# A change to a kernel

A Trainium2 kernel in raw Bass. Each change is traced through the code before it is run; then its result is given, and at the end why.

## The inputs

From the reference program:

~~~python
D_MODEL = 2048
BATCH = 1
SEQ = 256
DEPTH = 1
BRANCH_WIDTH = 1024
N_BRANCHES = 3
BLOCK_Q = 128
NORM_EPS = 1e-6
DA_HEADS = 8
DA_HEAD_DIM = 64
DA_V_DIM = 2 * DA_HEAD_DIM
ML_HEADS = 4
ML_QK_DIM = 128
ML_V_DIM = 256
ML_CONV = 4
ML_CHUNK = 64
ML_QK_WIDTH = 2 * ML_HEADS * ML_QK_DIM
DSA_HEADS = 8
DSA_LATENT = 256
DSA_V_DIM = 128
IDX_HEADS = 16
IDX_DIM = 64
IDX_TOPK_MAX = 256
IN_SPLITS = (
    DA_HEADS * 2 * DA_HEAD_DIM,
    DA_HEADS * 2 * DA_HEAD_DIM,
    DA_HEADS * DA_V_DIM,
    BRANCH_WIDTH,
    ML_QK_WIDTH,
    ML_HEADS * ML_V_DIM,
    2 * ML_HEADS,
    BRANCH_WIDTH,
    BRANCH_WIDTH,
    DSA_HEADS * DSA_LATENT,
    DSA_LATENT,
    IDX_HEADS * IDX_DIM,
    IDX_DIM,
    IDX_HEADS,
    BRANCH_WIDTH,
    N_BRANCHES * D_MODEL,
)
N_IN = sum(IN_SPLITS)
kernel_name = "hybrid_diffattn_mlstm_dsa_gated"
_drawn_inputs = setup_inputs
def setup_inputs(seed: int = 0) -> dict:
    key = jax.random.key(seed)
    ks = jax.random.split(key, 16)
    nrm = jax.random.normal
    f32 = jnp.float32
    x = nrm(ks[0], (BATCH, SEQ, D_MODEL), f32)
    pre_norm_g = 1.0 + 0.02 * nrm(ks[1], (DEPTH, D_MODEL), f32)
    w_in = nrm(ks[2], (DEPTH, D_MODEL, N_IN), f32) * (D_MODEL ** -0.5)
    da_lambda = 0.1 * nrm(ks[3], (DEPTH, 4, DA_HEAD_DIM), f32)
    da_norm_g = 1.0 + 0.02 * nrm(ks[4], (DEPTH, DA_V_DIM), f32)
    ml_conv_w = nrm(ks[5], (DEPTH, ML_CONV, ML_QK_WIDTH), f32) * (ML_CONV ** -0.5)
    ml_conv_b = 0.02 * nrm(ks[6], (DEPTH, ML_QK_WIDTH), f32)
    base = jnp.stack([jnp.zeros((ML_HEADS,), f32), jnp.linspace(3.0, 6.0, ML_HEADS, dtype=f32)])
    ml_gate_b = base[None] + 0.1 * nrm(ks[7], (DEPTH, 2, ML_HEADS), f32)
    ml_norm_g = 1.0 + 0.02 * nrm(ks[8], (DEPTH, ML_V_DIM), f32)
    dsa_kv_norm_g = 1.0 + 0.02 * nrm(ks[9], (DEPTH, DSA_LATENT), f32)
    dsa_ik_norm_g = 1.0 + 0.02 * nrm(ks[10], (DEPTH, IDX_DIM), f32)
    dsa_w_uv = nrm(ks[11], (DEPTH, DSA_HEADS, DSA_LATENT, DSA_V_DIM), f32) * (DSA_LATENT ** -0.5)
    w_branch = nrm(ks[12], (DEPTH, N_BRANCHES, BRANCH_WIDTH, D_MODEL), f32) * (BRANCH_WIDTH ** -0.5)
    w_out = nrm(ks[13], (DEPTH, D_MODEL, D_MODEL), f32) * (D_MODEL ** -0.5)
    post_norm_g = 1.0 + 0.02 * nrm(ks[14], (DEPTH, D_MODEL), f32)
    return {"x": x, "pre_norm_g": pre_norm_g, "w_in": w_in, "da_lambda": da_lambda,
            "da_norm_g": da_norm_g, "ml_conv_w": ml_conv_w, "ml_conv_b": ml_conv_b,
            "ml_gate_b": ml_gate_b, "ml_norm_g": ml_norm_g, "dsa_kv_norm_g": dsa_kv_norm_g,
            "dsa_ik_norm_g": dsa_ik_norm_g, "dsa_w_uv": dsa_w_uv, "w_branch": w_branch,
            "w_out": w_out, "post_norm_g": post_norm_g}
def setup_inputs(seed=0):
    import zlib
    import numpy as np
    out = dict(_drawn_inputs(seed))
    spreads = {}
    factors = {'da_lambda': 8.0,
     'da_norm_g': 4.81,
     'ml_conv_b': 8.0,
     'ml_norm_g': 7.666,
     'dsa_kv_norm_g': 8.0,
     'dsa_ik_norm_g': 3.815,
     'post_norm_g': 3.942}
    for name, (base, spread) in spreads.items():
        noise = np.random.default_rng([zlib.crc32(name.encode()), seed]).standard_normal(out[name].shape)
        drawn = base * np.exp(spread * noise) if base else spread * noise
        out[name] = __import__('jax').numpy.asarray(drawn.astype(out[name].dtype))
    for name, factor in factors.items():
        out[name] = (out[name] * factor).astype(out[name].dtype)
    return out
~~~

## The kernel

This version passes the check below. Parts that the changes do not touch are left out, as marked.

~~~python
import math
from contextlib import ExitStack
import concourse.bass as bass
from concourse import mybir
F32 = mybir.dt.float32
F32R = mybir.dt.float32r
ALU = mybir.AluOpType
ACT = mybir.ActivationFunctionType
AX = mybir.AxisListType
P = 128
D_MODEL = 2048
SEQ = 256
TILES = SEQ // P
KT = D_MODEL // P
WIDTH = 1024
YT = WIDTH // P
BRANCHES = 3
EPS = 1e-6
LAM_INIT = 0.8 - 0.6 * math.exp(0.0)
DA_HEADS, DA_DIM, DA_V = 8, 64, 128
ML_HEADS, ML_QK, ML_V, ML_CONV = 4, 128, 256, 4
DSA_HEADS, DSA_LATENT, DSA_V = 8, 256, 128
IDX_HEADS, IDX_DIM, TOPK = 16, 64, SEQ // 4
COL_A = 0
COL_ML_QKV = 4096
COL_ML_IF = 6144
COL_ML_OZ = 6152
COL_DSA_Q = 8200
COL_DSA_KV = 10248
COL_IQ = 10504
COL_IK = 11528
COL_DSA_Z = 11608
COL_GATES = 12632
KV0, IK0, IW0, IF0, SMALL = 0, 256, 320, 336, 344
X_LOADS = 4
GROUP = 512
UNIT_KT = 2
RING = 4
AHEAD = 4
FULL_UNITS = KT // UNIT_KT
HALF_UNITS = YT // UNIT_KT
IDX_TURNS = 2
MASKED = -1e38
TAKEN = -3e38
class Part:
    def __init__(self, unit0, group0, turns, units, groups):
        self.unit0, self.group0, self.turns, self.units, self.groups = unit0, group0, turns, units, groups
    def unit(self, i, k):
        return i * self.units + (self.unit0 + k)
    def group(self, i, k):
        return i * self.groups + (self.group0 + k)
    def next(self, turns, units, groups):
        return Part(self.unit0 + self.turns * self.units, self.group0 + self.turns * self.groups,
                    turns, units, groups)
EARLY_UNITS = {6: (0,), 7: (1, 2, 3)}
PS = Part(0, 0, 1, FULL_UNITS, 1)
PA = PS.next(4, 2 * FULL_UNITS, 2)
PB = PA.next(4, 2 * FULL_UNITS, 2)
PC = PB.next(4, 2 * FULL_UNITS, 2)
PAIR_UNITS = FULL_UNITS + HALF_UNITS
PP = [PC.next(4, PAIR_UNITS, 2)]
PP.append(PP[0].next(4, PAIR_UNITS, 2))
PP.append(PP[1].next(4, PAIR_UNITS, 2))
PO = PP[2].next(1, 4 * FULL_UNITS, 4)
ALL_UNITS = PO.unit0 + PO.units
def landed_count(part, i, k):
    use = (part.unit0 + k) // RING
    if part is PS and use < 2:
        return 48 * (use + 1)
    return i * (16 * part.units // RING) + (16 * (use - 2) + 96 + 16)
def split_span(part, k):
    n = k + AHEAD
    return SMALL if part is PS and n < FULL_UNITS else GROUP
class Steps:
    def __init__(self, engine, sem):
        self.engine, self.sem, self.base, self.k, self.per, self.i = engine, sem, 0, 0, 0, 0
    def enter(self, i, per):
        self.base, self.i, self.per, self.k = self.base + self.k, i, per, 0
    def leave(self, turns):
        assert self.k == self.per, (self.k, self.per)
        self.base, self.k, self.per, self.i = self.base + turns * self.per, 0, 0, 0
    def step(self, instruction):
        self.k += 1
        instruction.then_inc(self.sem, 1)
        self.engine.wait_ge(self.sem, self.i * self.per + (self.base + self.k))
def build(nc, x, pre_norm_g, w_in, da_lambda, da_norm_g, ml_conv_w, ml_conv_b, ml_gate_b, ml_norm_g,
          dsa_kv_norm_g, dsa_ik_norm_g, dsa_w_uv, w_branch, w_out, post_norm_g, out):
    with ExitStack() as ctx:
        def sb(name, shape, dt=F32):
            return ctx.enter_context(nc.sbuf_tensor(name, shape, dt))
        def sem(name):
            return ctx.enter_context(nc.semaphore(name))
        xhi = sb("xhi", [P, KT, SEQ], F32R)
        xlo = sb("xlo", [P, KT, SEQ], F32R)
# ... lines 95 to 97 left out
        area0 = sb("area0", [P, TILES, 4096])
# ... lines 99 to 101 left out
        mixed = sb("mixed", [P, TILES, D_MODEL])
# ... lines 103 to 109 left out
        cols = sb("cols", [P, 56])
# ... lines 111 to 116 left out
        tiny = sb("tiny", [P, 168])
# ... lines 118 to 128 left out
        sso, rstdo = tiny[:, 68:76].rearrange("p (t g) -> p t g", t=TILES), tiny[:, 76:78]
# ... lines 130 to 134 left out
        forget_t = tiny[:, 156:164].rearrange("p (t h) -> p t h", t=TILES)
        conv_h = tiny[:, 132:142].rearrange("p (a j) -> p a j", a=2)
        wait_carrier = tiny[:, 166:167]
        one = tiny[:, 142:143]
        spare = [tiny[:, 143 + n:144 + n] for n in range(10)]
        def view(base, at, *shape):
            n = 1
            for s in shape:
                n *= s
            flat = base[:, at:at + n]
            if len(shape) == 2:
                return flat.rearrange("p (a b) -> p a b", a=shape[0])
            if len(shape) == 3:
                return flat.rearrange("p (a b c) -> p a b c", a=shape[0], b=shape[1])
            return flat
        early = mixed[:, :, :].rearrange("p t n -> p (t n)")
        x_sb = mixed
        turned = area0[:, :, :].rearrange("p t n -> p (t n)")[:, 0:KT * SEQ].rearrange("p (k s) -> p k s", k=KT)
        da_q, da_k, da_v = (view(early, 256 * n, TILES, P) for n in range(3))
        da_qkT = view(early, 768, 2, SEQ)
        da_s = view(early, 1280, 2, 3 * P)
# ... lines 156 to 194 left out
        out_sb = area0[:, :, 0:D_MODEL]
        x_again = area0[:, :, D_MODEL:2 * D_MODEL]
        post_g = area1[:, 0, D_MODEL:2 * D_MODEL]
        stream = [[ctx.enter_context(nc.psum_tensor(f"stream{g}{t}", [P, GROUP], F32)) for t in range(TILES)]
                  for g in range(2)]
        M = [ctx.enter_context(nc.psum_tensor(f"mixer{n}", [P, GROUP], F32)) for n in range(4)]
        banks = [stream[0][0], stream[0][1], stream[1][0], stream[1][1], *M]
        merge_banks = M + stream[PP[2].group0 % 2] + M[0:2]
        def out_pair(g):
            return (PO.group0 + 1 + g) % 2
        x_landed = [sem(f"x_landed{n}") for n in range(X_LOADS)]
        rows_landed = sem("rows_landed")
        consts_landed = sem("consts_landed")
        raw_landed = [sem(f"raw_landed{n}") for n in range(RING)]
        uv_landed = sem("uv_landed")
        end_landed = sem("end_landed")
        stored = sem("stored")
        whi_ready = sem("whi_ready")
        wlo_ready = sem("wlo_ready")
        units_done = sem("units_done")
        banks_free = sem("banks_free")
        masks_ready = sem("masks_ready")
        dve_step, act_step, pool_step = sem("dve_step"), sem("act_step"), sem("pool_step")
        ssx_ready, msx_ready, stdx_ready = sem("ssx_ready"), sem("msx_ready"), sem("stdx_ready")
        cols_turned, cols_ready = sem("cols_turned"), sem("cols_ready")
        rstdx_ready, x_turned, h_ready = sem("rstdx_ready"), sem("x_turned"), sem("h_ready")
        xhi_ready, xlo_ready = sem("xhi_ready"), sem("xlo_ready")
        lam_sum_ready, lam_exp_ready = sem("lam_sum_ready"), sem("lam_exp_ready")
        kv_ms_ready, kv_std_ready, kv_normed = sem("kv_ms_ready"), sem("kv_std_ready"), sem("kv_normed")
# ... lines 224 to 240 left out
        gate_tanh, prod_ready, mixed_added, iw_fetched = (sem("gate_tanh"), sem("prod_ready"), sem("mixed_added"),
                                                          sem("iw_fetched"))
# ... lines 243 to 247 left out
                                                          sem("dsa_ob_ready"))
        dsa_out, dsa_y, dsa_tz = sem("dsa_out"), sem("dsa_y"), sem("dsa_tz")
        merged_psum, merged_hi, merged_lo = sem("merged_psum"), sem("merged_hi"), sem("merged_lo")
        out_copied = sem("out_copied")
        out_ss, out_ms, out_std, y_scaled, y_final = (sem("out_ss"), sem("out_ms"), sem("out_std"), sem("y_scaled"),
                                                     sem("y_final"))
        ROW_OUT = D_MODEL // GROUP
        x_d = x[0].rearrange("(t p) d -> p t d", p=P)
        out_d = out[0].rearrange("(t p) d -> p t d", p=P)
# ... lines 257 to 261 left out
        def _(sp):
            def load_group(units, part, i, k0, source, col, ahead=False, waited=False):
                for u in range(units):
                    k = k0 + u
                    slot = (part.unit0 + k) % RING
                    if not (waited and u == 0):
                        sp.wait_ge(wlo_ready, part.unit(i, k) - RING + 1 + (ahead and u == units - 1))
                    sp.dma_start(raw[:, slot, :, :],
                                 source[:, UNIT_KT * u:UNIT_KT * (u + 1), bass.ds(col, GROUP)]
                                 ).then_inc(raw_landed[slot], 16)
            def load_small(u):
                slot = u % RING
                if u >= RING:
                    sp.wait_ge(wlo_ready, u - RING + 1)
                for at, col, n in ((KV0, COL_DSA_KV, DSA_LATENT), (IK0, COL_IK, IDX_DIM + IDX_HEADS),
                                   (IF0, COL_ML_IF, 2 * ML_HEADS)):
                    sp.dma_start(raw[:, slot, :, at:at + n],
                                 w_in_d[:, UNIT_KT * u:UNIT_KT * (u + 1), col:col + n]
                                 ).then_inc(raw_landed[slot], 16)
# ... lines 281 to 312 left out
            for b in range(BRANCHES):
                if b == 1:
                    sp.wait_ge(yb_ready, ML_HEADS * TILES)
                    sp.dma_start(w_uv, dsa_w_uv[0].rearrange("h (c p) v -> p h c v", p=P)).then_inc(uv_landed, 16)
                with sp.Fori(0, PP[b].turns) as i:
                    load_group(FULL_UNITS, PP[b], i, 0, w_in_d, i * GROUP + (COL_GATES + b * D_MODEL), ahead=True)
                    load_group(HALF_UNITS, PP[b], i, FULL_UNITS, w_branch_d[b], i * GROUP, waited=True)
            sp.wait_ge(y_psum, 8)
            for t in range(TILES):
                sp.dma_start(x_again[:, t, :], x_d[:, t, :]).then_inc(end_landed, 16)
            sp.dma_start(post_g, post_norm_g[0].partition_broadcast(P)).then_inc(end_landed, 16)
            for g in range(ROW_OUT):
                load_group(FULL_UNITS, PO, 0, g * FULL_UNITS, w_out_d, g * GROUP)
            for n in range(TILES * ROW_OUT):
                t, g = n // ROW_OUT, n % ROW_OUT
                sp.wait_ge(y_final, n + 1)
                sp.dma_start(out_d[:, t, g * GROUP:(g + 1) * GROUP],
                             out_sb[:, t, g * GROUP:(g + 1) * GROUP]).then_inc(stored, 16)
            sp.wait_ge(stored, 16 * TILES * ROW_OUT)
        @block.gpsimd
        def _(pool):
            steps = Steps(pool, pool_step)
# ... lines 335 to 346 left out
            nc.gpsimd.affine_select(out=selrow[:, :, :], in_=selrow[:, :, :], compare_op=ALU.not_equal, fill=1.0,
                                    base=0, pattern=[[-1, ML_HEADS], [0, P]], channel_multiplier=1
                                    ).then_inc(masks_ready, 1)
            for b in range(8):
                pool.wait_ge(xhi_ready, b + 1)
                nc.gpsimd.tensor_tensor(xlo[:, 2 * b:2 * b + 2, :], turned[:, 2 * b:2 * b + 2, :],
                                        xhi[:, 2 * b:2 * b + 2, :].bitcast(F32), ALU.subtract).then_inc(xlo_ready, 1)
            pool.wait_ge(banks_free, 4 + 2 * PB.group0)
            pool.wait_ge(consts_landed, 6 * 16)
            def fetch_da(head, parts):
                for n in parts:
                    nc.gpsimd.tensor_copy((da_q, da_k, da_v)[n], area0[:, :, bass.ds(head * P + n * WIDTH, P)]
                                          ).then_inc(da_v_fetched if n == 2 else da_fetched, 1)
            for n, to in enumerate((da_q, da_k)):
                nc.gpsimd.tensor_copy(to, area0[:, :, n * WIDTH:n * WIDTH + P]).then_inc(da_fetched, 1)
            with pool.Fori(0, PB.turns) as i:
                for s in range(2):
# ... lines 364 to 400 left out
            with pool.Fori(0, IDX_TURNS) as i:
                for s in range(4):
                    pool.wait_ge(units_done, PP[0].unit(i, 3 * s))
                    nc.gpsimd.tensor_copy(iq_sb, area0[:, :, bass.ds(i * 512 + (2048 + P * s), P)]
                                          ).then_inc(idx_fetched, 1)
                    pool.wait_ge(idx_added, i * 16 + (4 * s + 1))
                    nc.gpsimd.tensor_copy(iw_pair, small[:, :, bass.ds(i * 8 + (IW0 + 2 * s), 2)]
                                          ).then_inc(iw_fetched, 1)
            with pool.Fori(0, PP[1].turns) as i:
                for s in range(2):
                    h = i * 2 + s
                    pool.wait_ge(units_done, PP[1].unit(i, 6 * s))
                    nc.gpsimd.tensor_copy(dsa_q, area0[:, :, bass.ds(h * DSA_LATENT, DSA_LATENT)]
                                          ).then_inc(dsa_fetched, 1)
            pool.wait_ge(end_landed, 48)
            for n in range(TILES * ROW_OUT):
                t, g = n // ROW_OUT, n % ROW_OUT
                pool.wait_ge(y_scaled, n + 1)
                to = out_sb[:, t, g * GROUP:(g + 1) * GROUP]
                nc.gpsimd.tensor_tensor(to, to, x_again[:, t, g * GROUP:(g + 1) * GROUP], ALU.add).then_inc(y_final, 1)
        @block.scalar
        def _(act):
            def round_unit(part, i, k):
                n = k + AHEAD
                slot = (part.unit0 + n) % RING
                width = SMALL if part is PS and n < FULL_UNITS else GROUP
                act.wait_ge(raw_landed[slot], landed_count(part, i, n))
                if part.unit0 + n >= RING:
                    act.wait_ge(units_done, part.unit(i, n) - RING + 1)
                nc.scalar.activation(whi[:, slot, :, 0:width], raw[:, slot, :, 0:width], ACT.Copy
                                     ).then_inc(whi_ready, 1)
            def take_group(part, i, k_end, bank_pair, to, width=GROUP):
                act.wait_ge(units_done, part.unit(i, k_end))
                for t in range(TILES):
                    nc.scalar.activation(to[t], stream[bank_pair][t][:, 0:width], ACT.Copy, scale=rstdx[:, t:t + 1]
                                         ).then_inc(banks_free, 1)
            act.wait_ge(cols_turned, 1)
            nc.scalar.activation(cols[:, :], M[0][:, 0:56], ACT.Copy).then_inc(cols_ready, 1)
            for b in range(8):
                act.wait_ge(h_ready, 2 * b + 2)
                nc.scalar.activation(xhi[:, 2 * b:2 * b + 2, :], turned[:, 2 * b:2 * b + 2, :], ACT.Copy
                                     ).then_inc(xhi_ready, 1)
                for u in EARLY_UNITS.get(b, ()):
                    round_unit(PS, 0, u - AHEAD)
            for t in range(TILES):
                nc.scalar.activation(area1[:, t, 0:D_MODEL], x_sb[:, t, :], ACT.Square,
                                     accum_out=ssx[:, t:t + 1]).then_inc(ssx_ready, 1)
            act.wait_ge(msx_ready, 1)
            nc.scalar.activation(rstdx, rstdx, ACT.Sqrt).then_inc(stdx_ready, 1)
            for u in range(FULL_UNITS):
                round_unit(PS, 0, u)
            act.wait_ge(rstdx_ready, 2)
            take_group(PS, 0, FULL_UNITS, 0, [small[:, t, :] for t in range(TILES)], SMALL)
            act.wait_ge(lam_sum_ready, 2)
# ... lines 455 to 538 left out
            def gates(part, i, n0):
                act.wait_ge(units_done, part.unit(i, FULL_UNITS))
                act.wait_ge(prod_ready, i * 2 + (2 * n0 + 2))
                for t in range(TILES):
                    nc.scalar.activation(sig[:, t, :], stream[part.group0 % 2][t][:, :], ACT.Tanh,
                                         scale=half_rstdx[:, t:t + 1]).then_inc(gate_tanh, 1)
# ... lines 545 to 566 left out
            def turn_y(n):
                for b in range(4):
                    act.wait_ge(y_psum, 4 * n + b + 1)
                    nc.scalar.activation(yhi[:, 2 * b:2 * b + 2, :], M[b][:, :].rearrange("p (k s) -> p k s", k=2),
                                         ACT.Copy).then_inc(yhi_ready, 1)
            act.wait_ge(units_done, PP[1].unit0)
            turn_y(0)
            with act.Fori(0, PP[1].turns) as i:
                for v in range(PAIR_UNITS):
# ... lines 576 to 598 left out
                    if v == FULL_UNITS - 1:
                        gates(PP[1], i, 4)
            act.wait_ge(units_done, PP[2].unit0)
            turn_y(1)
            with act.Fori(0, PP[2].turns) as i:
                for v in range(PAIR_UNITS):
                    round_unit(PP[2], i, v)
                    if v == FULL_UNITS - 1:
                        gates(PP[2], i, 8)
            for b in range(8):
                act.wait_ge(merged_psum, b + 1)
                nc.scalar.activation(xhi[:, 2 * b:2 * b + 2, :], merge_banks[b][:, :].rearrange("p (k s) -> p k s", k=2),
                                     ACT.Copy).then_inc(merged_hi, 1)
            for g in range(ROW_OUT):
                for u in range(FULL_UNITS):
                    if PO.unit0 + g * FULL_UNITS + u + AHEAD < ALL_UNITS:
                        round_unit(PO, 0, g * FULL_UNITS + u)
                act.wait_ge(units_done, PO.unit0 + (g + 1) * FULL_UNITS)
                pair = stream[out_pair(g)]
                for t in range(TILES):
                    nc.scalar.activation(mixed[:, t, 0:GROUP], pair[t][:, :], ACT.Square,
                                         accum_out=sso[:, t, g:g + 1]).then_inc(out_ss, 1)
                    nc.scalar.activation(out_sb[:, t, g * GROUP:(g + 1) * GROUP], pair[t][:, :], ACT.Copy
                                         ).then_inc(out_copied, 1)
            act.wait_ge(out_ms, 1)
            nc.scalar.activation(rstdo, rstdo, ACT.Sqrt).then_inc(out_std, 1)
        @block.vector
        def _(dve):
            steps = Steps(dve, dve_step)
            def split_unit(part, i, k):
                n = k + AHEAD
                slot = (part.unit0 + n) % RING
                width = SMALL if part is PS and n < FULL_UNITS else GROUP
                dve.wait_ge(whi_ready, part.unit(i, n) + 1)
                nc.vector.tensor_tensor(wlo[:, slot, :, 0:width], raw[:, slot, :, 0:width],
                                        whi[:, slot, :, 0:width].bitcast(F32), ALU.subtract).then_inc(wlo_ready, 1)
            nc.vector.memset(spare[0], 0.0).then_inc(banks_free, 4)
            nc.vector.memset(spare[1], 0.0).then_inc(da_o_out, 1)
# ... lines 637 to 639 left out
            nc.vector.memset(spare[6], 0.0).then_inc(dsa_y, 1)
            nc.vector.memset(spare[7], 0.0).then_inc(gate_tanh, 2)
            nc.vector.memset(spare[8], 0.0).then_inc(prod_ready, 2)
            steps.step(nc.vector.memset(one, 1.0))
            dve.wait_ge(cols_ready, 1)
            for b in range(8):
                dve.wait_ge(x_turned, b + 1)
                for k in range(2 * b, 2 * b + 2):
                    nc.vector.tensor_scalar(turned[:, k, :], banks[b][:, (k % 2) * SEQ:(k % 2 + 1) * SEQ],
                                            cols[:, 40 + k:41 + k], None, ALU.mult).then_inc(h_ready, 1)
                for u in EARLY_UNITS.get(b, ()):
                    split_unit(PS, 0, u - AHEAD)
            dve.wait_ge(ssx_ready, 2)
            nc.vector.tensor_scalar(rstdx, ssx, 1.0 / D_MODEL, EPS, ALU.mult, ALU.add).then_inc(msx_ready, 1)
            dve.wait_ge(stdx_ready, 1)
            nc.vector.reciprocal(rstdx, rstdx).then_inc(rstdx_ready, 1)
            dve.wait_ge(rstdx_ready, 1)
            nc.vector.tensor_scalar(half_rstdx, rstdx, 0.5, None, ALU.mult).then_inc(rstdx_ready, 1)
            for u in range(FULL_UNITS):
                split_unit(PS, 0, u)
# ... lines 660 to 836 left out
            def gate_branch(part, i, n0):
                dve.wait_ge(units_done, part.unit(i, PAIR_UNITS))
                dve.wait_ge(gate_tanh, i * 2 + (2 * n0 + 4))
                for t in range(TILES):
                    columns = mixed[:, t, bass.ds(i * GROUP, GROUP)]
                    nc.vector.scalar_tensor_tensor(prod[:, t, :] if n0 else columns, sig[:, t, :], 1.0,
                                                   stream[(part.group0 + 1) % 2][t][:, :], ALU.add, ALU.mult
                                                   ).then_inc(prod_ready, 1)
                if n0:
                    for t in range(TILES):
                        dve.wait_ge(prod_ready, i * 2 + (2 * n0 + t + 3))
                        columns = mixed[:, t, bass.ds(i * GROUP, GROUP)]
                        nc.vector.tensor_tensor(columns, columns, prod[:, t, :], ALU.add).then_inc(mixed_added, 1)
# ... lines 850 to 867 left out
            def carry_wait():
                nc.vector.tensor_copy(wait_carrier, causal[:, 0:1])
# ... lines 870 to 886 left out
            def turn_y(n):
                for b in range(4):
                    dve.wait_ge(yhi_ready, 4 + 4 * n + b + 1)
                    nc.vector.tensor_tensor(ylo[:, 2 * b:2 * b + 2, :], M[b][:, :].rearrange("p (k s) -> p k s", k=2),
                                            yhi[:, 2 * b:2 * b + 2, :].bitcast(F32), ALU.subtract
                                            ).then_inc(ylo_ready, 1)
# ... lines 893 to 923 left out
                steps.leave(PP[1].turns)
            turn_y(1)
            dve.wait_ge(mixed_added, 2 * PP[1].turns)
            with dve.Fori(0, PP[2].turns) as i:
                for v in range(PAIR_UNITS):
                    split_unit(PP[2], i, v)
                gate_branch(PP[2], i, 8)
            for b in range(8):
                dve.wait_ge(merged_hi, b + 1)
                nc.vector.tensor_tensor(xlo[:, 2 * b:2 * b + 2, :],
                                        merge_banks[b][:, :].rearrange("p (k s) -> p k s", k=2),
                                        xhi[:, 2 * b:2 * b + 2, :].bitcast(F32), ALU.subtract).then_inc(merged_lo, 1)
            for k in range(PO.units - AHEAD):
                split_unit(PO, 0, k)
            dve.wait_ge(out_ss, TILES * ROW_OUT)
            steps.step(nc.vector.tensor_reduce(rstdo, sso, AX.X, ALU.add))
            nc.vector.tensor_scalar(rstdo, rstdo, 1.0 / D_MODEL, EPS, ALU.mult, ALU.add).then_inc(out_ms, 1)
            dve.wait_ge(out_std, 1)
            dve.wait_ge(end_landed, 48)
            dve.wait_ge(out_copied, TILES * ROW_OUT)
            steps.step(nc.vector.reciprocal(rstdo, rstdo))
            for n in range(TILES * ROW_OUT):
                t, g = n // ROW_OUT, n % ROW_OUT
                to = out_sb[:, t, g * GROUP:(g + 1) * GROUP]
                nc.vector.scalar_tensor_tensor(to, to, rstdo[:, t:t + 1], post_g[:, g * GROUP:(g + 1) * GROUP],
                                               ALU.mult, ALU.mult).then_inc(y_scaled, 1)
        @block.tensor
        def _(pe):
            def multiply(part, i, k, u, units, bank_pair, left_hi, left_lo, width=GROUP):
                slot = (part.unit0 + k) % RING
                pe.wait_ge(wlo_ready, part.unit(i, k) + 1)
                for j in range(UNIT_KT):
                    kt = UNIT_KT * u + j
                    first, final = kt == 0, kt == UNIT_KT * units - 1
                    for t in range(TILES):
                        to = stream[bank_pair][t][:, 0:width]
                        tokens = slice(t * P, (t + 1) * P)
                        high, low = whi[:, slot, j, 0:width], wlo[:, slot, j, 0:width]
                        nc.tensor.matmul(to, left_hi[:, kt, tokens], high, start=first, stop=False)
                        nc.tensor.matmul(to, left_hi[:, kt, tokens], low, start=False, stop=False)
                        last = nc.tensor.matmul(to, left_lo[:, kt, tokens], high, start=False, stop=final)
                last.then_inc(units_done, 1)
            def open_banks(part, i, k):
                pe.wait_ge(banks_free, i * (2 * part.groups) + (2 * (part.group0 + k) + 2))
# ... lines 968 to 970 left out
            def turn_x(b):
                if b % 2 == 0:
                    pe.wait_ge(x_landed[b // 2], 16)
                if b == 4:
                    pe.wait_ge(cols_ready, 1)
                for j in range(2):
                    for t in range(TILES):
                        kt = 2 * b + j
                        last = nc.tensor.transpose(banks[b][:, j * SEQ + t * P:j * SEQ + (t + 1) * P],
                                                   x_sb[:, t, kt * P:(kt + 1) * P], ident[:, :])
                last.then_inc(x_turned, 1)
            for b in range(8):
                turn_x(b)
            pe.wait_ge(h_ready, 4)
            for u in range(FULL_UNITS):
                pe.wait_ge(xlo_ready, u + 1)
                multiply(PS, 0, u, u, FULL_UNITS, 0, xhi, xlo, SMALL)
            with pe.Fori(0, PA.turns) as i:
                for g in range(2):
# ... lines 990 to 1090 left out
            def gate_units(part, i, v, n0):
                if v == 0:
                    pe.wait_ge(gate_tanh, i * 2 + (2 * n0 + 2))
                multiply(part, i, v, v, FULL_UNITS, part.group0 % 2, xhi, xlo)
            def branch_units(part, i, v, n0, ylo_count):
                if v == FULL_UNITS:
                    pe.wait_ge(prod_ready, i * 2 + (2 * n0 + 2))
                    pe.wait_ge(banks_free, 4 + 2 * PP[0].group0)
                    pe.wait_ge(ylo_ready, ylo_count)
                multiply(part, i, v, v - FULL_UNITS, HALF_UNITS, (part.group0 + 1) % 2, yhi, ylo)
            def turn_y(area):
                for b in range(4):
                    for j in range(2):
                        for t in range(TILES):
                            kt = 2 * b + j
                            last = nc.tensor.transpose(M[b][:, j * SEQ + t * P:j * SEQ + (t + 1) * P],
                                                       area[:, t, 3 * WIDTH + kt * P:3 * WIDTH + (kt + 1) * P],
                                                       ident[:, :])
                    last.then_inc(y_psum, 1)
# ... lines 1110 to 1196 left out
            def turn_merged(b):
                for j in range(2):
                    for t in range(TILES):
                        kt = 2 * b + j
                        last = nc.tensor.transpose(merge_banks[b][:, j * SEQ + t * P:j * SEQ + (t + 1) * P],
                                                   mixed[:, t, kt * P:(kt + 1) * P], ident[:, :])
                last.then_inc(merged_psum, 1)
            pe.wait_ge(gate_tanh, 2 + 2 * 4 * BRANCHES)
            pe.wait_ge(mixed_added, 2 * (4 * (BRANCHES - 1) - 1))
            for b in range(6):
                turn_merged(b)
            for g in range(ROW_OUT):
                if g == 0:
                    pe.wait_ge(prod_ready, 2 + 2 * 4 * BRANCHES)
                elif g == 1:
                    pe.wait_ge(merged_lo, 6)
                else:
                    pe.wait_ge(out_copied, TILES * (g - 1))
                for u in range(FULL_UNITS):
                    if g == 0:
                        pe.wait_ge(merged_lo, u + 1)
                    multiply(PO, 0, g * FULL_UNITS + u, u, FULL_UNITS, out_pair(g), xhi, xlo)
                    if g == 0 and u == 1:
                        pe.wait_ge(mixed_added, 2 * 4 * (BRANCHES - 1))
                        turn_merged(6)
                        turn_merged(7)
_INS = ["x", "pre_norm_g", "w_in", "da_lambda", "da_norm_g", "ml_conv_w", "ml_conv_b", "ml_gate_b", "ml_norm_g",
        "dsa_kv_norm_g", "dsa_ik_norm_g", "dsa_w_uv", "w_branch", "w_out", "post_norm_g"]
def kernel(**inputs):
    import numpy as np
    import concourse.bacc as bacc
    from concourse.bass_utils import run_bass_kernel_spmd
    nc = bacc.Bacc("TRN2", target_bir_lowering=False, num_devices=1)
    arrays, args = {}, []
    for name in _INS:
        a = np.ascontiguousarray(inputs[name])
        arrays[f"in_{name}"] = a
        args.append(nc.dram_tensor(f"in_{name}", a.shape, mybir.dt.from_np(a.dtype), kind="ExternalInput").ap())
    out = nc.dram_tensor("out_0", (1, SEQ, D_MODEL), F32, kind="ExternalOutput").ap()
    build(nc, *args, out)
    result = run_bass_kernel_spmd(nc, [arrays], core_ids=[0])
    return result.results[0]["out_0"]
~~~

## The check

Each version is built for the chip and then run in the instruction-level simulator with its race detector on. The run must end, and the outputs must be finite and agree with the reference within bounds. A version can fail by a data race, a semaphore race, a deadlock, NaN or inf, wrong values, a read of memory that it has not written, or a refusal by the build. The simulator fills memory that was never written with NaN and refuses most reads of bytes that still belong to an earlier tile.

## Change 1, to the kernel above

~~~diff
--- before.py
+++ after.py
@@ -52,7 +52,7 @@
     def next(self, turns, units, groups):
         return Part(self.unit0 + self.turns * self.units, self.group0 + self.turns * self.groups,
                     turns, units, groups)
-EARLY_UNITS = {6: (0,), 7: (1, 2, 3)}
+EARLY_UNITS = {5: (0,), 7: (1, 2, 3)}
 PS = Part(0, 0, 1, FULL_UNITS, 1)
 PA = PS.next(4, 2 * FULL_UNITS, 2)
 PB = PA.next(4, 2 * FULL_UNITS, 2)
@@ -63,6 +63,8 @@
 PP.append(PP[1].next(4, PAIR_UNITS, 2))
 PO = PP[2].next(1, 4 * FULL_UNITS, 4)
 ALL_UNITS = PO.unit0 + PO.units
+FINAL_DVE = ((0, slice(0, 2 * GROUP)), (0, slice(2 * GROUP, 4 * GROUP)), (1, slice(0, GROUP)))
+FINAL_POOL = ((1, slice(3 * GROUP, 4 * GROUP)), (1, slice(2 * GROUP, 3 * GROUP)), (1, slice(GROUP, 2 * GROUP)))
 def landed_count(part, i, k):
     use = (part.unit0 + k) // RING
     if part is PS and use < 2:
@@ -135,6 +137,7 @@
         forget_t = tiny[:, 156:164].rearrange("p (t h) -> p t h", t=TILES)
         conv_h = tiny[:, 132:142].rearrange("p (a j) -> p a j", a=2)
         wait_carrier = tiny[:, 166:167]
+        sqrt_first = tiny[:, 167:168]
         one = tiny[:, 142:143]
         spare = [tiny[:, 143 + n:144 + n] for n in range(10)]
         def view(base, at, *shape):
@@ -149,7 +152,6 @@
             return flat
         early = mixed[:, :, :].rearrange("p t n -> p (t n)")
         x_sb = mixed
-        turned = area0[:, :, :].rearrange("p t n -> p (t n)")[:, 0:KT * SEQ].rearrange("p (k s) -> p k s", k=KT)
         da_q, da_k, da_v = (view(early, 256 * n, TILES, P) for n in range(3))
         da_qkT = view(early, 768, 2, SEQ)
         da_s = view(early, 1280, 2, 3 * P)
@@ -199,9 +201,8 @@
                   for g in range(2)]
         M = [ctx.enter_context(nc.psum_tensor(f"mixer{n}", [P, GROUP], F32)) for n in range(4)]
         banks = [stream[0][0], stream[0][1], stream[1][0], stream[1][1], *M]
-        merge_banks = M + stream[PP[2].group0 % 2] + M[0:2]
         def out_pair(g):
-            return (PO.group0 + 1 + g) % 2
+            return (PP[2].group0 + g) % 2
         x_landed = [sem(f"x_landed{n}") for n in range(X_LOADS)]
         rows_landed = sem("rows_landed")
         consts_landed = sem("consts_landed")
@@ -217,7 +218,7 @@
         dve_step, act_step, pool_step = sem("dve_step"), sem("act_step"), sem("pool_step")
         ssx_ready, msx_ready, stdx_ready = sem("ssx_ready"), sem("msx_ready"), sem("stdx_ready")
         cols_turned, cols_ready = sem("cols_turned"), sem("cols_ready")
-        rstdx_ready, x_turned, h_ready = sem("rstdx_ready"), sem("x_turned"), sem("h_ready")
+        rstdx_ready, x_turned = sem("rstdx_ready"), sem("x_turned")
         xhi_ready, xlo_ready = sem("xhi_ready"), sem("xlo_ready")
         lam_sum_ready, lam_exp_ready = sem("lam_sum_ready"), sem("lam_exp_ready")
         kv_ms_ready, kv_std_ready, kv_normed = sem("kv_ms_ready"), sem("kv_std_ready"), sem("kv_normed")
@@ -248,9 +249,8 @@
                                                           sem("dsa_ob_ready"))
         dsa_out, dsa_y, dsa_tz = sem("dsa_out"), sem("dsa_y"), sem("dsa_tz")
         merged_psum, merged_hi, merged_lo = sem("merged_psum"), sem("merged_hi"), sem("merged_lo")
-        out_copied = sem("out_copied")
-        out_ss, out_ms, out_std, y_scaled, y_final = (sem("out_ss"), sem("out_ms"), sem("out_std"), sem("y_scaled"),
-                                                     sem("y_final"))
+        out_taken, out_ss, out_ms, out_std = sem("out_taken"), sem("out_ss"), sem("out_ms"), sem("out_std")
+        rstdo_ready, y_scaled, y_dve, y_pool = sem("rstdo_ready"), sem("y_scaled"), sem("y_dve"), sem("y_pool")
         ROW_OUT = D_MODEL // GROUP
         x_d = x[0].rearrange("(t p) d -> p t d", p=P)
         out_d = out[0].rearrange("(t p) d -> p t d", p=P)
@@ -323,12 +323,12 @@
             sp.dma_start(post_g, post_norm_g[0].partition_broadcast(P)).then_inc(end_landed, 16)
             for g in range(ROW_OUT):
                 load_group(FULL_UNITS, PO, 0, g * FULL_UNITS, w_out_d, g * GROUP)
-            for n in range(TILES * ROW_OUT):
-                t, g = n // ROW_OUT, n % ROW_OUT
-                sp.wait_ge(y_final, n + 1)
-                sp.dma_start(out_d[:, t, g * GROUP:(g + 1) * GROUP],
-                             out_sb[:, t, g * GROUP:(g + 1) * GROUP]).then_inc(stored, 16)
-            sp.wait_ge(stored, 16 * TILES * ROW_OUT)
+            for ended, parts, n in ((y_dve, FINAL_DVE, 0), (y_pool, FINAL_POOL, 0), (y_dve, FINAL_DVE, 1),
+                                    (y_pool, FINAL_POOL, 1), (y_dve, FINAL_DVE, 2), (y_pool, FINAL_POOL, 2)):
+                t, columns = parts[n]
+                sp.wait_ge(ended, n + 1)
+                sp.dma_start(out_d[:, t, columns], out_sb[:, t, columns]).then_inc(stored, 16)
+            sp.wait_ge(stored, 16 * (len(FINAL_DVE) + len(FINAL_POOL)))
         @block.gpsimd
         def _(pool):
             steps = Steps(pool, pool_step)
@@ -347,10 +347,6 @@
             nc.gpsimd.affine_select(out=selrow[:, :, :], in_=selrow[:, :, :], compare_op=ALU.not_equal, fill=1.0,
                                     base=0, pattern=[[-1, ML_HEADS], [0, P]], channel_multiplier=1
                                     ).then_inc(masks_ready, 1)
-            for b in range(8):
-                pool.wait_ge(xhi_ready, b + 1)
-                nc.gpsimd.tensor_tensor(xlo[:, 2 * b:2 * b + 2, :], turned[:, 2 * b:2 * b + 2, :],
-                                        xhi[:, 2 * b:2 * b + 2, :].bitcast(F32), ALU.subtract).then_inc(xlo_ready, 1)
             pool.wait_ge(banks_free, 4 + 2 * PB.group0)
             pool.wait_ge(consts_landed, 6 * 16)
             def fetch_da(head, parts):
@@ -413,11 +409,10 @@
                     nc.gpsimd.tensor_copy(dsa_q, area0[:, :, bass.ds(h * DSA_LATENT, DSA_LATENT)]
                                           ).then_inc(dsa_fetched, 1)
             pool.wait_ge(end_landed, 48)
-            for n in range(TILES * ROW_OUT):
-                t, g = n // ROW_OUT, n % ROW_OUT
+            for n, (t, columns) in enumerate(FINAL_POOL):
                 pool.wait_ge(y_scaled, n + 1)
-                to = out_sb[:, t, g * GROUP:(g + 1) * GROUP]
-                nc.gpsimd.tensor_tensor(to, to, x_again[:, t, g * GROUP:(g + 1) * GROUP], ALU.add).then_inc(y_final, 1)
+                to = out_sb[:, t, columns]
+                nc.gpsimd.tensor_tensor(to, to, x_again[:, t, columns], ALU.add).then_inc(y_pool, 1)
         @block.scalar
         def _(act):
             def round_unit(part, i, k):
@@ -436,10 +431,12 @@
                                          ).then_inc(banks_free, 1)
             act.wait_ge(cols_turned, 1)
             nc.scalar.activation(cols[:, :], M[0][:, 0:56], ACT.Copy).then_inc(cols_ready, 1)
+            act.wait_ge(cols_ready, 1)
             for b in range(8):
-                act.wait_ge(h_ready, 2 * b + 2)
-                nc.scalar.activation(xhi[:, 2 * b:2 * b + 2, :], turned[:, 2 * b:2 * b + 2, :], ACT.Copy
-                                     ).then_inc(xhi_ready, 1)
+                act.wait_ge(x_turned, b + 1)
+                for k in range(2 * b, 2 * b + 2):
+                    nc.scalar.activation(xhi[:, k, :], banks[b][:, (k % 2) * SEQ:(k % 2 + 1) * SEQ], ACT.Copy,
+                                         scale=cols[:, 40 + k:41 + k]).then_inc(xhi_ready, 1)
                 for u in EARLY_UNITS.get(b, ()):
                     round_unit(PS, 0, u - AHEAD)
             for t in range(TILES):
@@ -605,23 +602,32 @@
                     round_unit(PP[2], i, v)
                     if v == FULL_UNITS - 1:
                         gates(PP[2], i, 8)
-            for b in range(8):
+            def merged_high(b):
                 act.wait_ge(merged_psum, b + 1)
-                nc.scalar.activation(xhi[:, 2 * b:2 * b + 2, :], merge_banks[b][:, :].rearrange("p (k s) -> p k s", k=2),
+                nc.scalar.activation(xhi[:, 2 * b:2 * b + 2, :], M[b % 4][:, :].rearrange("p (k s) -> p k s", k=2),
                                      ACT.Copy).then_inc(merged_hi, 1)
+            for b in range(4):
+                merged_high(b)
+            act.wait_ge(lam_sum_ready, 2)
+            nc.scalar.activation(sqrt_first, one, ACT.Sqrt)
             for g in range(ROW_OUT):
                 for u in range(FULL_UNITS):
+                    if g == 0 and u == 2:
+                        for b in range(4, 8):
+                            merged_high(b)
                     if PO.unit0 + g * FULL_UNITS + u + AHEAD < ALL_UNITS:
                         round_unit(PO, 0, g * FULL_UNITS + u)
                 act.wait_ge(units_done, PO.unit0 + (g + 1) * FULL_UNITS)
-                pair = stream[out_pair(g)]
                 for t in range(TILES):
-                    nc.scalar.activation(mixed[:, t, 0:GROUP], pair[t][:, :], ACT.Square,
+                    nc.scalar.activation(mixed[:, t, 0:GROUP], stream[out_pair(g)][t][:, :], ACT.Square,
                                          accum_out=sso[:, t, g:g + 1]).then_inc(out_ss, 1)
-                    nc.scalar.activation(out_sb[:, t, g * GROUP:(g + 1) * GROUP], pair[t][:, :], ACT.Copy
-                                         ).then_inc(out_copied, 1)
             act.wait_ge(out_ms, 1)
             nc.scalar.activation(rstdo, rstdo, ACT.Sqrt).then_inc(out_std, 1)
+            act.wait_ge(rstdo_ready, 1)
+            act.wait_ge(out_taken, TILES * ROW_OUT)
+            for t, columns in FINAL_POOL:
+                nc.scalar.activation(out_sb[:, t, columns], out_sb[:, t, columns], ACT.Copy, scale=rstdo[:, t:t + 1]
+                                     ).then_inc(y_scaled, 1)
         @block.vector
         def _(dve):
             steps = Steps(dve, dve_step)
@@ -643,10 +649,11 @@
             steps.step(nc.vector.memset(one, 1.0))
             dve.wait_ge(cols_ready, 1)
             for b in range(8):
-                dve.wait_ge(x_turned, b + 1)
                 for k in range(2 * b, 2 * b + 2):
-                    nc.vector.tensor_scalar(turned[:, k, :], banks[b][:, (k % 2) * SEQ:(k % 2 + 1) * SEQ],
-                                            cols[:, 40 + k:41 + k], None, ALU.mult).then_inc(h_ready, 1)
+                    dve.wait_ge(xhi_ready, k + 1)
+                    nc.vector.scalar_tensor_tensor(xlo[:, k, :], banks[b][:, (k % 2) * SEQ:(k % 2 + 1) * SEQ],
+                                                   cols[:, 40 + k:41 + k], xhi[:, k, :].bitcast(F32),
+                                                   ALU.mult, ALU.subtract).then_inc(xlo_ready, 1)
                 for u in EARLY_UNITS.get(b, ()):
                     split_unit(PS, 0, u - AHEAD)
             dve.wait_ge(ssx_ready, 2)
@@ -924,29 +931,45 @@
                 steps.leave(PP[1].turns)
             turn_y(1)
             dve.wait_ge(mixed_added, 2 * PP[1].turns)
-            with dve.Fori(0, PP[2].turns) as i:
+            with dve.Fori(0, PP[2].turns - 1) as i:
                 for v in range(PAIR_UNITS):
                     split_unit(PP[2], i, v)
                 gate_branch(PP[2], i, 8)
-            for b in range(8):
+            for v in range(PAIR_UNITS):
+                split_unit(PP[2], PP[2].turns - 1, v)
+            def merged_low(b):
                 dve.wait_ge(merged_hi, b + 1)
-                nc.vector.tensor_tensor(xlo[:, 2 * b:2 * b + 2, :],
-                                        merge_banks[b][:, :].rearrange("p (k s) -> p k s", k=2),
+                nc.vector.tensor_tensor(xlo[:, 2 * b:2 * b + 2, :], M[b % 4][:, :].rearrange("p (k s) -> p k s", k=2),
                                         xhi[:, 2 * b:2 * b + 2, :].bitcast(F32), ALU.subtract).then_inc(merged_lo, 1)
-            for k in range(PO.units - AHEAD):
-                split_unit(PO, 0, k)
+            merged_low(0)
+            merged_low(1)
+            gate_branch(PP[2], PP[2].turns - 1, 8)
+            merged_low(2)
+            merged_low(3)
+            dve.wait_ge(end_landed, 48)
+            for g in range(ROW_OUT):
+                for u in range(FULL_UNITS):
+                    if g == 0 and u == 2:
+                        for b in range(4, 8):
+                            merged_low(b)
+                    if PO.unit0 + g * FULL_UNITS + u + AHEAD < ALL_UNITS:
+                        split_unit(PO, 0, g * FULL_UNITS + u)
+                dve.wait_ge(units_done, PO.unit0 + (g + 1) * FULL_UNITS)
+                for t in range(TILES):
+                    columns = slice(g * GROUP, (g + 1) * GROUP)
+                    nc.vector.tensor_tensor(out_sb[:, t, columns], stream[out_pair(g)][t][:, :], post_g[:, columns],
+                                            ALU.mult).then_inc(out_taken, 1)
             dve.wait_ge(out_ss, TILES * ROW_OUT)
             steps.step(nc.vector.tensor_reduce(rstdo, sso, AX.X, ALU.add))
             nc.vector.tensor_scalar(rstdo, rstdo, 1.0 / D_MODEL, EPS, ALU.mult, ALU.add).then_inc(out_ms, 1)
             dve.wait_ge(out_std, 1)
-            dve.wait_ge(end_landed, 48)
-            dve.wait_ge(out_copied, TILES * ROW_OUT)
-            steps.step(nc.vector.reciprocal(rstdo, rstdo))
-            for n in range(TILES * ROW_OUT):
-                t, g = n // ROW_OUT, n % ROW_OUT
-                to = out_sb[:, t, g * GROUP:(g + 1) * GROUP]
-                nc.vector.scalar_tensor_tensor(to, to, rstdo[:, t:t + 1], post_g[:, g * GROUP:(g + 1) * GROUP],
-                                               ALU.mult, ALU.mult).then_inc(y_scaled, 1)
+            nc.vector.reciprocal(rstdo, rstdo).then_inc(rstdo_ready, 1)
+            dve.wait_ge(rstdo_ready, 1)
+            dve.wait_ge(out_taken, TILES * ROW_OUT)
+            for t, columns in FINAL_DVE:
+                to = out_sb[:, t, columns]
+                nc.vector.scalar_tensor_tensor(to, to, rstdo[:, t:t + 1], x_again[:, t, columns],
+                                               ALU.mult, ALU.add).then_inc(y_dve, 1)
         @block.tensor
         def _(pe):
             def multiply(part, i, k, u, units, bank_pair, left_hi, left_lo, width=GROUP):
@@ -981,9 +1004,9 @@
                 last.then_inc(x_turned, 1)
             for b in range(8):
                 turn_x(b)
-            pe.wait_ge(h_ready, 4)
+            pe.wait_ge(xlo_ready, 4)
             for u in range(FULL_UNITS):
-                pe.wait_ge(xlo_ready, u + 1)
+                pe.wait_ge(xlo_ready, UNIT_KT * (u + 1))
                 multiply(PS, 0, u, u, FULL_UNITS, 0, xhi, xlo, SMALL)
             with pe.Fori(0, PA.turns) as i:
                 for g in range(2):
@@ -1198,28 +1221,29 @@
                 for j in range(2):
                     for t in range(TILES):
                         kt = 2 * b + j
-                        last = nc.tensor.transpose(merge_banks[b][:, j * SEQ + t * P:j * SEQ + (t + 1) * P],
+                        last = nc.tensor.transpose(M[b % 4][:, j * SEQ + t * P:j * SEQ + (t + 1) * P],
                                                    mixed[:, t, kt * P:(kt + 1) * P], ident[:, :])
                 last.then_inc(merged_psum, 1)
-            pe.wait_ge(gate_tanh, 2 + 2 * 4 * BRANCHES)
             pe.wait_ge(mixed_added, 2 * (4 * (BRANCHES - 1) - 1))
-            for b in range(6):
+            for b in range(4):
                 turn_merged(b)
             for g in range(ROW_OUT):
                 if g == 0:
+                    pe.wait_ge(gate_tanh, 2 + 2 * 4 * BRANCHES)
+                elif g == 1:
                     pe.wait_ge(prod_ready, 2 + 2 * 4 * BRANCHES)
-                elif g == 1:
-                    pe.wait_ge(merged_lo, 6)
                 else:
-                    pe.wait_ge(out_copied, TILES * (g - 1))
+                    pe.wait_ge(out_taken, TILES * (g - 1))
+                    pe.wait_ge(out_ss, TILES * (g - 1))
                 for u in range(FULL_UNITS):
                     if g == 0:
                         pe.wait_ge(merged_lo, u + 1)
                     multiply(PO, 0, g * FULL_UNITS + u, u, FULL_UNITS, out_pair(g), xhi, xlo)
                     if g == 0 and u == 1:
                         pe.wait_ge(mixed_added, 2 * 4 * (BRANCHES - 1))
-                        turn_merged(6)
-                        turn_merged(7)
+                        pe.wait_ge(merged_lo, 4)
+                        for b in range(4, 8):
+                            turn_merged(b)
 _INS = ["x", "pre_norm_g", "w_in", "da_lambda", "da_norm_g", "ml_conv_w", "ml_conv_b", "ml_gate_b", "ml_norm_g",
         "dsa_kv_norm_g", "dsa_ik_norm_g", "dsa_w_uv", "w_branch", "w_out", "post_norm_g"]
 def kernel(**inputs):
~~~

### Trace

1. Hunks in order.
- `EARLY_UNITS`: unit 0 moves from b=6 to b=5. It touches slot 0 of `raw`, `whi`, `wlo`.
- `FINAL_DVE`, `FINAL_POOL`: the last stage is split by column ranges.
- `sqrt_first = tiny[:, 167:168]` is new. `turned`, `merge_banks`, `h_ready`, `out_copied` and `y_final` go.
- `out_pair` is renumbered. `out_taken`, `rstdo_ready`, `y_dve`, `y_pool` are new.
- SP: six stores instead of eight. Pool: the eight `xlo` subtractions go, and three adds remain.
- ACT: `xhi` comes straight from `banks[b]`; merges use `M[b % 4]`; an early Sqrt is added; Square only, then three scaled copies.
- DVE: `xlo` comes from PSUM; the last PP[2] turn is peeled; `out_taken` products and the final fused operations are added.
- PE: waits on `xlo_ready`, four plus four merge transposes, and new waits per output group.

2. Opening stage, who orders what. ACT waits `x_turned >= b+1`, writes `xhi[:, k, :]` and increments `xhi_ready`. DVE waits `xhi_ready >= k+1` and writes `xlo[:, k, :]`.
- k=0: x_turned 1, xhi_ready 1, xlo_ready 1. k=7: b=3, xhi_ready 8. k=15: b=7, x_turned 8, xhi_ready 16.
- `cols` is written by ACT and now read by ACT as a scale; the added `act.wait_ge(cols_ready, 1)` separates the two, and DVE has its own wait.
- M[0] held the turned columns; `turn_x(4)` still waits for `cols_ready`.

3. Operands of that stage. `scalar_tensor_tensor` has one PSUM tensor (`banks[b]`), one SBUF tensor (`xhi`) and an SBUF pointer scalar, all starting at partition 0. That respects the one-PSUM-input limit. The arithmetic is x·g − xhi, as before. ACT's scale is a `[P,1]` column, the form already used with `rstdx`.

4. Do the PS multiplies overwrite banks too soon? They write `stream[0]`, banks 0 and 1, that is k=0..3. `pe.wait_ge(xlo_ready, 4)` means DVE has finished k=0..3, and each of those followed ACT's read. Unit u then waits 2(u+1): 2 at u=0, 8 at u=3, 16 at u=7, which covers kt 2u and 2u+1. Closed by `UNIT_KT * (u + 1)`.

5. Does moving unit 0 to b=5 stall? ACT waits `raw_landed[0] >= 48`: `load_small(0)` makes three DMAs of 16 and waits for nothing when u < RING. The place of those calls in SP is left out. DVE at b=5 waits `whi_ready >= 1`, which ACT supplies after k=11. DVE itself has passed k=11 by then, so there is no circle.

6. Do ACT and DVE read one PSUM bank at once? Yes. After k=2b, ACT goes on to the other half of `banks[b]` while DVE reads the first half. In the output stage, both Square and the product wait only for `units_done >= PO.unit0 + 8(g+1)` and read the same `stream[out_pair(g)][t]`. The Trainium skill (PSUM) says any two engines on one bank and quadrant at once raise a collision on the chip, reads against reads included. No bytes are written in either pair, so no value can depend on the order. Whether this check counts read with read as a bank conflict is not shown by the printed lines. This stays open as a risk.

7. Removed `turned` and the Pool subtractions. Pool next waits `banks_free >= 4 + 2*9 = 22`, long after the opening, so its writes to `early` (the bytes of `x_sb`) come after PE's transposes and ACT's Squares. The Squares formerly followed `h_ready` 16; they now follow x_turned 8, so all of x has landed.

8. Group numbers. group0: PS 0, PA 1, PB 9, PC 17, PP 25, 33, 41, PO 49. PP[2] gates use pair 1 and branches pair 0. New `out_pair(0)` = 41 % 2 = 1, then 0, 1, 0.
- g=0 writes pair 1 after `gate_tanh >= 26` (2 + 24): all tanh reads done.
- g=1 writes pair 0 after `prod_ready >= 26`: the last gate product has read it.
- g=2 waits 2 on both `out_taken` and `out_ss`; g=3 waits 4. Both readers of groups 0 and 1 are therefore covered.

9. Peeled PP[2] turn: can DVE block on merges before its last `gate_branch`? PE's turn 3 needs prod_ready 6+18 = 24, reached after turn 2 (2+16+6). ACT's last `gates` needs the same 24. PE then waits mixed_added 14 = 8 + 6, also reached, and turns b=0..3, columns 0..1023, which belong to turns 0 and 1. ACT's `merged_high(0)` gives merged_hi 1, and `merged_low(0)` proceeds. Then `gate_branch` waits units_done for PP[2] and gate_tanh 6+20 = 26, both independent of later DVE work. No cycle.

10. Merges 4..7. PE does units 0 and 1 with merged_lo 1 and 2, then waits mixed_added 16 and merged_lo 4 before reusing M[0..3]. DVE supplies both before its g loop.
- ACT at u=0 rounds PO unit 4 after units_done PO+1; at u=1, unit 5 after PO+2. PE completes both before the transposes. ACT at u=2 waits merged_psum 5..8.
- DVE splits units 4 and 5, then waits merged_hi 5..8.
- PE at u=2 and u=3 needs merged_lo 3 and 4 and `wlo` of units 2 and 3, split in the peeled turn. u=4 needs merged_lo 5. u=7 needs 8.
- The circle closes in the order PE, ACT, DVE, PE without a missing step.

11. Do merges overwrite `xhi` in use? `merged_psum` sits on a PE transpose after all PP[2] multiplies; matmuls complete in program order by the Trainium skill's TensorE page. `xlo` follows `merged_hi`.

12. `mixed[:, t, 0:GROUP]` is Square's scratch. PE read those columns at b=0,1, and ACT waited merged_psum 2 before. Transposes b=4..7 touch 1024 and up. Disjoint.

13. `sqrt_first`: `tiny` is 168 wide, so column 167 is in bounds. Some `tiny` views are left out; the visible ones end at 167 exclusive. `one` was stepped on DVE before that queue's later work, and `lam_sum_ready >= 2` is kept in front. Nothing reads the result.

14. Output values. `end_landed` 48 = two x loads and `post_g`; DVE waits for it before the first product. out_taken and out_ss reach 8 each. DVE reduces, ACT takes the root, DVE inverts, and `rstdo_ready` 1 gates both users. DVE computes product·rstdo + x; ACT scales and Pool adds x. Ranges: row tile 0 columns 0:1024 and 1024:2048, row tile 1 columns 0:512 on DVE; 1536:2048, 1024:1536, 512:1024 on Pool. Each column appears once. Pool touches only SBUF.

15. Stores. SP waits y_dve 1, y_pool 1, 2, 2, 3, 3; each has a single incrementing engine in order. `stored` ends at 6·16 = 96, matching the wait. ACT's in-place copies wait `out_taken` 8, and Pool waits `y_scaled` n+1.

16. Weighing: counts, bank reuse and cycles all close. The riskiest new access is PE's reuse of `stream[out_pair(g)]` under two readers, closed by `pe.wait_ge(out_taken, TILES * (g - 1))` with its `out_ss` twin. The remaining doubt is the ACT and DVE read pair of step 6, first met at b=0, which would be a bank conflict if counted. The forecast is a pass, with that reservation.

Verdict before the run: it passes the check (chance of passing: 74 in 100).

### Result

The version failed with a data race.

~~~text
PsumBankConflict: PSUM bank conflict (core 0): DVE READ(stream00) and the earlier Activation READ(stream00) both use PSUM bank 0, partitions 0-31, and nothing orders them: the earlier instruction is Activation instruction #3 and engine DVE is only synchronized with Activation instructions through #2.
Prior Instruction I-1431 : ACT Activation out=[dt.float32r@xhi_set+256:[[4096, 128], [1, 256]]] in=[dt.float32@stream00_set+256:[[512, 128], [1, 256]], 0, dt.float32@cols_set+41:[[56, 128], [1, 1]], 0] func=ActivationFunctionType.Copy  update:S[xhi_ready]++1
Current Instruction I-2592 : DVE TensorScalarPtr wait:S[xhi_ready]>=1 out=[dt.float32r@xlo_set:[[4096, 128], [1, 256]]] in=[dt.float32@stream00_set:[[512, 128], [1, 256]], dt.float32@cols_set+40:[[56, 128], [1, 1]], dt.float32@xhi_set:[[4096, 128], [1, 256]]] op0=AluOpType.mult reverse0=False op1=AluOpType.subtract reverse1=False apply_transpose=False is_tensor_scalar_addr=False is_scalar_tensor_tensor=True is_tensor_tensor_scan=False negate_second_output=False  update:S[xlo_ready]++1
~~~

## Trying a fix

Step 6 found this: DVE's k=0 read of `stream00`, released by `xhi_ready` 1, is unordered against Activation #3, the k=1 read in bank 0. The repair must order the two readers per bank, here and in step 6's output pair, where DVE must follow each Square.

~~~diff
--- before.py
+++ after.py
@@ -650,6 +650,6 @@
             dve.wait_ge(cols_ready, 1)
             for b in range(8):
+                dve.wait_ge(xhi_ready, 2 * b + 2)
                 for k in range(2 * b, 2 * b + 2):
-                    dve.wait_ge(xhi_ready, k + 1)
                     nc.vector.scalar_tensor_tensor(xlo[:, k, :], banks[b][:, (k % 2) * SEQ:(k % 2 + 1) * SEQ],
                                                    cols[:, 40 + k:41 + k], xhi[:, k, :].bitcast(F32),
@@ -958,4 +958,5 @@
                 for t in range(TILES):
                     columns = slice(g * GROUP, (g + 1) * GROUP)
+                    dve.wait_ge(out_ss, g * TILES + t + 1)
                     nc.vector.tensor_tensor(out_sb[:, t, columns], stream[out_pair(g)][t][:, :], post_g[:, columns],
                                             ALU.mult).then_inc(out_taken, 1)
~~~

DVE now enters `banks[b]` after both ACT reads, while ACT moves to another bank; each product follows its own Square. The new counts end at 16 and 8, exactly what ACT supplies. ACT's Squares need only units that DVE has already split, so no cycle appears. What remains is a second fault hidden behind the first, in the peeled turn, the merges or a left-out view of `tiny`; the printed counts there close. Chance of passing: 85 in 100.

The patched version passed the check.

The pass confirms both new orders together: DVE enters `banks[b]` after ACT's two reads, and each product follows its Square. It proves neither hunk alone, and the patched version was not run on a chip. The patch cures the fault. It gives up only the overlap of the two readers within one bank, and keeps the direct PSUM reads and the division of work. No printed line shows another such pair.

## Why change 1 failed

The rule is the one on the Trainium skill's PSUM page: two engines must not be in one bank and quadrant at once, whether the accesses are reads or writes and even on disjoint columns. Before the change each bank had one reader at a time. DVE alone read the turned x in the opening banks, since ACT took its input from `turned` in SBUF, and ACT did both the Square and the copy of an output bank. If the reads overlap on a chip, that page gives status 1004 and mostly wrong data.

The trace in hindsight. Step 6 found the pair and both places, then let it go: "no value can depend on the order". The page it cited says that colliding readers mostly get wrong data, so on a chip that clause is false. The other clause, that the printed lines do not show whether read with read counts, should have lowered the forecast more. What was left to compute was the order: a per-half count releases DVE while ACT's second read of the bank is still free. Step 2 recorded those counts without asking this. Step 8's "Both readers of groups 0 and 1 are therefore covered" holds against PE's reuse, not between the readers. Step 16 called PE's reuse of the output banks the riskiest new access, though its waits close it, and forecast a pass over an open fault. The patched version orders both places, with `2 * b + 2` and `g * TILES + t + 1`.

To carry over. When a change lets two of TensorE, ScalarE and VectorE use one PSUM bank and quadrant, require waits that order each access of one engine against each access of the other, disjoint columns and read with read included. A count that covers only the first of one engine's two accesses leaves the second unordered.
